# A change to a kernel

A Trainium2 kernel in Tile for eight cores. Each change is traced through the code before it is run; then its result is given, and at the end why.

## The inputs

From the reference program:

~~~python
D_MODEL = 1024
BATCH = 1
SEQ = 1024
DEPTH = 1
HEAD_DIM = 64
FOX_HEADS = 8
DIL_GROUPS = ((128, 1), (512, 4), (2048, 16))
DIL_HEADS_PER_GROUP = 4
DIL_HEADS = DIL_HEADS_PER_GROUP * len(DIL_GROUPS)
D_FF = 4 * D_MODEL
ROPE_THETA = 500000.0
ROPE_DIM = HEAD_DIM // 4
Q_BLOCK = 128
EPS = 1e-6
NEG_INF = -1e30
FOX_W = FOX_HEADS * HEAD_DIM
DIL_W = DIL_HEADS * HEAD_DIM
DIL_OUT_W = DIL_HEADS_PER_GROUP * HEAD_DIM
IN_SPLIT_SIZES = (FOX_W, FOX_W, FOX_W, FOX_HEADS, DIL_W, DIL_W, DIL_W, D_MODEL, D_MODEL)
D_IN = sum(IN_SPLIT_SIZES)
kernel_name = 'hybrid_fox_dilated_gated_block'
_drawn_inputs = setup_float32
def setup_float32(seed: int = 0) -> dict:
    key = jax.random.key(0)
    ks = jax.random.split(key, 12)
    f32 = jnp.float32
    def nrm(k, shape, fan_in):
        return jax.random.normal(k, shape, f32) * (fan_in ** -0.5)
    return {
        'x': jax.random.normal(ks[0], (BATCH, SEQ, D_MODEL), f32),
        'norm_attn_g': 1.0 + 0.02 * jax.random.normal(ks[1], (DEPTH, D_MODEL), f32),
        'w_in': nrm(ks[2], (DEPTH, D_MODEL, D_IN), D_MODEL),
        'b_forget': 2.0 + 0.5 * jax.random.normal(ks[3], (DEPTH, FOX_HEADS), f32),
        'w_branch_a': nrm(ks[4], (DEPTH, FOX_W, D_MODEL), FOX_W),
        'w_branch_b': nrm(ks[5], (DEPTH, DIL_OUT_W, D_MODEL), DIL_OUT_W),
        'w_out': nrm(ks[6], (DEPTH, D_MODEL, D_MODEL), D_MODEL),
        'norm_mlp_g': 1.0 + 0.02 * jax.random.normal(ks[7], (DEPTH, D_MODEL), f32),
        'w_up': nrm(ks[8], (DEPTH, D_MODEL, D_FF), D_MODEL),
        'w_down': nrm(ks[9], (DEPTH, D_FF, D_MODEL), D_FF),
        'norm_final_g': 1.0 + 0.02 * jax.random.normal(ks[10], (D_MODEL,), f32),
    }
def setup_float32(seed=0):
    import zlib
    import numpy as np
    out = dict(_drawn_inputs(seed))
    spreads = {}
    factors = {'norm_attn_g': 6.822, 'norm_mlp_g': 8.932, 'norm_final_g': 8.483}
    for name, (base, spread) in spreads.items():
        noise = np.random.default_rng([zlib.crc32(name.encode()), seed]).standard_normal(out[name].shape)
        drawn = base * np.exp(spread * noise) if base else spread * noise
        out[name] = __import__('jax').numpy.asarray(drawn.astype(out[name].dtype))
    for name, factor in factors.items():
        out[name] = (out[name] * factor).astype(out[name].dtype)
    return out
def setup_inputs():
    return {k: jnp.asarray(v).astype(jnp.bfloat16) for k, v in setup_float32(0).items()}
~~~

## The kernel

This version passes the check below.

~~~python
import numpy as np
import concourse.bass as bass
from concourse import mybir
F32 = mybir.dt.float32
BF16 = mybir.dt.bfloat16
F16 = mybir.dt.float16
ACT = mybir.ActivationFunctionType
ALU = mybir.AluOpType
AX = mybir.AxisListType
NEG = -1.0e30
EPS = 1e-6
NW = 15
GROUPS = [list(range(8))]
def input_shard_spec():
    return {}
def _np_bf16():
    import ml_dtypes
    return ml_dtypes.bfloat16
def _tables():
    i = np.arange(128)
    tau = np.where(i < 64, 2 * i, 2 * (i - 64) + 1)
    m = np.arange(128)
    out = {}
    out["ident"] = np.eye(128)
    ok = tau[None, :] <= tau[:, None]
    out["fS"] = np.where(ok, 0, NEG)
    out["fT"] = np.where(ok.T, 0, NEG)
    d = m[:, None] - m[None, :]
    g2 = [np.where((d % 8 == 0) & (d + 128 * j >= 0), 0, NEG) for j in (3, 2, 1, 0)]
    g1 = [np.where((d % 2 == 0) & (d + 128 * j >= 0) & (d + 128 * j <= 256), 0, NEG) for j in (0, 1, 2)]
    MS, MT = [], []
    for p in range(2):
        g0 = {}
        for e in (-1, 0, 1):
            diff = (2 * m + p)[:, None] - (128 * e + tau)[None, :]
            g0[e] = np.where((diff >= 0) & (diff <= 128), 0, NEG)
        blocks = g2 + [g0[0], g0[1], g1[0], g1[1], g0[-1], g1[2]]
        MS.append(np.concatenate(blocks, 1))
        MT.append(np.concatenate([b.T for b in blocks], 1))
    out["MS"] = np.stack(MS)
    out["MT"] = np.stack(MT)
    inv = np.power(np.float32(500000.0), -np.arange(8, dtype=np.float32) * 2.0 / 16)
    def cs(t):
        a = (t.astype(np.float32)[..., None] * inv).astype(np.float32)
        c, s_ = np.cos(a), np.sin(a)
        return np.concatenate([c, c, s_, s_], -1).astype(np.float32)
    ropeA = cs(128 * np.arange(8)[None, :] + tau[:, None]).reshape(128, 256)
    ropeB = np.stack([cs(2 * (128 * np.arange(4)[None, :] + m[:, None]) + p).reshape(128, 128) for p in range(2)])
    tri = (tau[:, None] <= tau[None, :]).astype(np.float32)
    return out, np.concatenate([tri, np.ones((128, 128), np.float32), ropeA], 1), ropeB
def kernel(tc, ins, outs):
    nc = tc.nc
    x = ins["x"]
    w_in = ins["w_in"][0].rearrange("(k p) c -> p k c", p=128)
    wa_d = ins["w_branch_a"][0].rearrange("(k p) c -> p k c", p=128)
    wb_d = ins["w_branch_b"][0].rearrange("(k p) c -> p k c", p=128)
    wo_d = ins["w_out"][0].rearrange("(k p) c -> p k c", p=128)
    wu_d = ins["w_up"][0].rearrange("(k p) c -> p k c", p=128)
    wd_d = ins["w_down"][0].rearrange("(k p) c -> p k c", p=128)
    out = outs[0]
    bf = _np_bf16()
    tabs, tri_np, ropeB_np = _tables()
    inl = {k: nc.inline_tensor(np.ascontiguousarray(v.astype(bf)), name="tb_" + k) for k, v in tabs.items()}
    inl_tri = nc.inline_tensor(np.ascontiguousarray(tri_np.astype(np.float32)), name="tb_tri")
    inl_rb = nc.inline_tensor(np.ascontiguousarray(ropeB_np), name="tb_ropeb")
    from contextlib import ExitStack
    st = ExitStack()
    with st:
        cst = st.enter_context(tc.sbuf_pool(name="cst", bufs=1))
        wk = st.enter_context(tc.sbuf_pool(name="wk", bufs=1))
        w8 = st.enter_context(tc.sbuf_pool(name="w8", bufs=NW))
        ps = st.enter_context(tc.psum_pool(name="ps", bufs=2))
        def P(name, shape=(128, 512), dt=F32):
            return ps.tile(list(shape), dt, name=name, tag="p", bufs=6)
        def PO(name, shape=(128, 512), dt=F32):
            return ps.tile(list(shape), dt, name=name, tag="po", bufs=2)
        def slot(name, shape, dt=BF16):
            return w8.tile(list(shape), dt, name=name, tag="w")
        ld = nc.sync.dma_start
        xt = []
        def load_x(R):
            t = xs_[R // 4][:, R % 4, :]
            xv = x[0, R * 128:(R + 1) * 128, :].rearrange("(i w) d -> w i d", w=2)
            for w in range(2):
                ld(out=t[w * 64:(w + 1) * 64, :], in_=xv[w])
            xt.append(t)
        nc.scalar.preload_act_table_set("natural_log_exp_and_others")
        xs_ = [slot("xA", [128, 4, 1024]), slot("xB", [128, 4, 1024])]
        load_x(0)
        g1v = cst.tile([128, 8], BF16, name="g1v")
        ld(out=g1v[:], in_=ins["norm_attn_g"][0].rearrange("(k p) -> p k", p=128))
        ident = cst.tile([128, 128], BF16, name="ident")
        ld(out=ident[:], in_=inl["ident"][:, :])
        load_x(1)
        pid = nc.sync.partition_id()
        par = pid % 2
        hj = pid // 2
        f64 = pid * 64
        j64 = hj * 64
        QB, KB, VB = 1544, 2312, 3080
        GA = 3848
        WA = slot("WA", [128, 8, 336])
        WB = slot("WB", [128, 8, 448])
        def lw(t, c, off, n=64):
            ld(out=t[:, :, c:c + n], in_=w_in[:, :, bass.ds(off, n)], allow_slow_non_contiguous=True)
        lw(WA, 0, j64 + VB)
        lw(WA, 64, f64 + 1024)
        lw(WA, 128, j64 + KB)
        lw(WA, 192, pid + 1536, 1)
        bfor = cst.tile([128, 1], BF16, name="bfor")
        ld(out=bfor[:], in_=ins["b_forget"][0:1, bass.ds(pid, 1)].to_broadcast([128, 1]))
        load_x(2)
        load_x(3)
        lw(WA, 208, f64)
        lw(WA, 272, f64 + 512)
        load_x(4)
        load_x(5)
        hTa = slot("hTa", [128, 4, 1024], F16)
        hTb = slot("hTb", [128, 4, 1024], F16)
        hown = slot("hown", [128, 8, 512], F16)
        def hk(k):
            return (hTa if k < 4 else hTb)[:, k % 4, :]
        idh = cst.tile([128, 128], F16, name="idh")
        nc.vector.tensor_copy(idh[:], ident[:])
        nhalf = cst.tile([128, 1], F32, name="nhalf")
        nc.vector.memset(nhalf[:], -0.5)
        qf = cst.tile([128, 1024], F16, name="qf")
        kf = cst.tile([128, 1024], F16, name="kf")
        qD = cst.tile([128, 3, 512], F16, name="qD")
        k0 = cst.tile([128, 1024], F16, name="k0")
        k1 = cst.tile([128, 512], F16, name="k1")
        k2 = cst.tile([128, 512], F16, name="k2")
        aA = cst.tile([128, 8, 216], F16, name="aA")
        aB = cst.tile([128, 4, 450], F16, name="aB")
        F4 = cst.tile([128, 8, 4], F16, name="F4")
        xrA = wk.tile([128, 8, 16], F32, name="xrA")
        xrB = wk.tile([128, 4, 5, 16], F32, name="xrB")
        zf = wk.tile([128, 8], F32, name="zf")
        one8 = wk.tile([128, 8], F32, name="one8")
        G = nc.gpsimd
        def memsets(i):
            if i == 0:
                G.memset(aA[:].rearrange("p r (a c) -> p r a c", a=3)[:, :, 0:2, 64:65], 1.0)
                G.memset(aB[:, :, 384:385], 1.0)
                G.memset(aB[:, :, 449:450], 1.0)
                G.memset(F4[:, :, 0:1], 64.0)
                G.memset(one8[:], 1.0)
            elif i == 1:
                G.memset(qf[64:128, :], 0.0)
            elif i == 2:
                G.memset(qf[64:68, :], 64.0)
            elif i == 3:
                G.memset(qf[64:65, :], 0.0)
            elif i == 4:
                G.memset(kf[64:128, :], 0.0)
            elif i == 5:
                G.memset(k0[64:128, :], 0.0)
                G.memset(k0[64:65, :], 64.0)
            elif i == 6:
                for t in (k1, k2):
                    G.memset(t[64:128, :], 0.0)
                    G.memset(t[64:65, :], 64.0)
            else:
                G.memset(qD[64:128], 0.0)
        wd = []
        def load_wd(i):
            n_, c = i // 4, i % 4
            t = slot("wd%d" % i, [128, 8, 512])
            ld(out=t[:], in_=wd_d[:, c * 8:(c + 1) * 8, n_ * 512:(n_ + 1) * 512])
            wd.append(t)
        def norm_tile(R):
            t = xt[R]
            ss = wk.tile([128, 1], F32, name="ss", tag="ss", bufs=4)
            junk = wk.tile([128, 1024], BF16, name="junk", tag="junk", bufs=2)
            nc.scalar.activation(junk[:], t[:], ACT.Square, accum_out=ss[:])
            r = wk.tile([128, 1], F32, name="rs", tag="rs", bufs=4)
            nc.vector.tensor_scalar(ss[:], ss[:], 1.0 / 1024, EPS, ALU.mult, ALU.add)
            G.tensor_tensor(r[:], ss[:], nhalf[:], ALU.pow)
            dg = wk.tile([128, 128], F16, name="dg", tag="dg", bufs=3)
            nc.vector.tensor_scalar(dg[:], ident[:], r[:], None, ALU.mult)
            pa, pb = P("pxa", (128, 4, 128)), P("pxb", (128, 4, 128))
            for k in range(8):
                nc.tensor.matmul((pa if k < 4 else pb)[:, k % 4, :], t[:, k * 128:(k + 1) * 128], dg[:], start=True, stop=True)
            cols = slice(R * 128, (R + 1) * 128)
            nc.vector.tensor_tensor(hTa[:, :, cols], pa[:], g1v[:, 0:4].unsqueeze(2).to_broadcast([128, 4, 128]), ALU.mult)
            nc.scalar.activation(hTb[:, 3, cols], pb[:, 3, :], ACT.Copy, scale=g1f[:, 7:8])
            nc.vector.tensor_tensor(hTb[:, 0:3, cols], pb[:, 0:3, :], g1v[:, 4:7].unsqueeze(2).to_broadcast([128, 3, 128]), ALU.mult)
            G.tensor_copy(hown[:, 0:4, R * 64:(R + 1) * 64], hTa[:, :, bass.ds(pv * 64 + R * 128, 64)])
            G.tensor_copy(hown[:, 4:8, R * 64:(R + 1) * 64], hTb[:, :, bass.ds(pv * 64 + R * 128, 64)])
        g1f = cst.tile([128, 8], F32, name="g1f")
        nc.vector.tensor_copy(g1f[:], g1v[:])
        def projA(R):
            pA = P("pA")
            for k in range(8):
                nc.tensor.matmul(pA[:, 0:193], hk(k)[:, R * 128:(R + 1) * 128], WA[:, k, 0:193], start=(k == 0), stop=(k == 7))
            nc.scalar.copy(aA[:, R, :].rearrange("p (a c) -> p a c", a=3)[:, :, 0:64], pA[:, 0:192].rearrange("p (a c) -> p a c", a=3))
            nc.vector.tensor_copy(xrA[:, R, :], pA[:, 128:144])
            nc.vector.tensor_scalar(zf[:, R:R + 1], pA[:, 192:193], bfor[:], None, ALU.add)
        def projQK(h):
            pq = P("pq")
            for k in range(8):
                nc.tensor.matmul(pq[:], WA[:, k, 208:336], hk(k)[:, h * 512:(h + 1) * 512], start=(k == 0), stop=(k == 7))
            nc.scalar.mul(qf[0:64, h * 512:(h + 1) * 512], pq[0:64, :], 0.125)
            nc.vector.tensor_copy(kf[0:64, h * 512:(h + 1) * 512], pq[64:128, :])
        for i, o_ in enumerate((QB, QB + 256, QB + 512, KB + 256, KB + 512, VB + 256, VB + 512)):
            lw(WB, i * 64, j64 + o_)
        load_x(6)
        load_x(7)
        pv = nc.gpsimd.partition_id() % 2
        rB = cst.tile([128, 4, 32], F32, name="rB")
        ld(out=rB[:].rearrange("p a b -> p (a b)"), in_=inl_rb[bass.ds(par, 1), :, :].rearrange("o p c -> (o p) c"))
        tri = cst.tile([128, 512], F32, name="tri")
        ld(out=tri[:], in_=inl_tri[:, :])
        def rope(xr, cos, sin, o1, o2, shp, nm, lo, hi):
            A_ = wk.tile(shp, F32, name="rpA" + nm)
            B_ = wk.tile(shp, F32, name="rpB" + nm)
            G.tensor_tensor(A_[:], xr, cos, ALU.mult)
            G.tensor_tensor(B_[:], xr, sin, ALU.mult)
            G.tensor_tensor(o1, lo(A_), hi(B_), ALU.subtract)
            G.tensor_tensor(o2, hi(A_), lo(B_), ALU.add)
        def projB(b):
            pB = [None]
            def part(k0_, k1_):
                if k0_ == 0:
                    pB[0] = P("pB")
                for k in range(k0_, k1_):
                    nc.tensor.matmul(pB[0][:, 0:448], hown[:, k, b * 128:(b + 1) * 128], WB[:, k, :], start=(k == 0), stop=(k == 7))
                if k1_ == 8:
                    nc.scalar.copy(aB[:, b, 0:384], pB[0][:, 0:384])
                    nc.vector.tensor_copy(aB[:, b, 385:449], pB[0][:, 384:448])
                    nc.vector.tensor_copy(xrB[:, b], pB[0][:, 0:320].rearrange("p (h d) -> p h d", d=64)[:, :, 0:16])
                    qk = aB[:, b, 0:320].rearrange("p (h d) -> p h d", d=64)
                    rope(xrB[:, b], rB[:, b, 0:16].unsqueeze(1).to_broadcast([128, 5, 16]),
                         rB[:, b, 16:32].unsqueeze(1).to_broadcast([128, 5, 16]),
                         qk[:, :, 0:8], qk[:, :, 8:16], [128, 5, 16], "b", lambda t: t[:, :, 0:8], lambda t: t[:, :, 8:16])
            return [lambda: part(0, 4), lambda: part(4, 8)]
        fillB = [projB(b) for b in range(4)]
        for R in range(8):
            norm_tile(R)
            memsets(R)
            if R >= 1:
                projA(R - 1)
            if R == 4:
                projQK(0)
            if R >= 6:
                for f in fillB[R - 6]:
                    f()
        fS = cst.tile([128, 128], BF16, name="fS")
        fT = cst.tile([128, 128], BF16, name="fT")
        ld(out=fS[:], in_=inl["fS"][:, :])
        ld(out=fT[:], in_=inl["fT"][:, :])
        MS = cst.tile([128, 1280], BF16, name="MS")
        MT = cst.tile([128, 1280], BF16, name="MT")
        ld(out=MS[:], in_=inl["MS"][bass.ds(par, 1), :, :].rearrange("o p c -> (o p) c"))
        ld(out=MT[:], in_=inl["MT"][bass.ds(par, 1), :, :].rearrange("o p c -> (o p) c"))
        wgb = slot("wgb", [128, 4096])
        wg = wgb[:, 0:2048].rearrange("p (k c) -> p k c", c=256)
        wb = wgb[:, 2048:4096].rearrange("p (k c) -> p k c", c=1024)
        for i in range(2):
            ld(out=wg[:, :, i * 128:(i + 1) * 128], in_=w_in[:, :, bass.ds(pid * 128 + (GA + i * 1024), 128)])
        xo = cst.tile([128, 1024], BF16, name="xo")
        xv = x[0, bass.ds(pid * 128, 128), :].rearrange("(i w) d -> w i d", w=2)
        for w in range(2):
            ld(out=xo[w * 64:(w + 1) * 64, :], in_=xv[w])
        wa = slot("wa", [128, 4, 1024])
        ld(out=wa[:], in_=wa_d)
        ld(out=wb, in_=wb_d)
        wo = []
        for n_ in range(2):
            t = slot("wo%d" % n_, [128, 8, 512])
            ld(out=t[:], in_=wo_d[:, :, n_ * 512:(n_ + 1) * 512])
            wo.append(t)
        g2v = cst.tile([128, 8], BF16, name="g2v")
        ld(out=g2v[:], in_=ins["norm_mlp_g"][0].rearrange("(k p) -> p k", p=128))
        gfv = cst.tile([128, 1024], BF16, name="gfv")
        ld(out=gfv[:], in_=ins["norm_final_g"][:].unsqueeze(0).to_broadcast([128, 1024]))
        wu = []
        def load_wu(c):
            t = slot("wu%d" % c, [128, 8, 512])
            ld(out=t[:], in_=wu_d[:, :, c * 512:(c + 1) * 512])
            wu.append(t)
        for c in range(4):
            load_wu(c)
        projA(7)
        az = wk.tile([128, 8], F32, name="az")
        nc.vector.tensor_scalar(az[:], zf[:], -1.0, None, ALU.mult)
        nc.vector.tensor_tensor(az[:], az[:], zf[:], ALU.min)
        nc.scalar.activation(az[:], az[:], ACT.Exp)
        nc.scalar.activation(az[:], az[:], ACT.Ln, bias=1.0)
        nc.scalar.preload_act_table_set("exp_and_others")
        lf = wk.tile([128, 8], F32, name="lf")
        nc.vector.scalar_tensor_tensor(lf[:], zf[:], 0.0, az[:], ALU.min, ALU.subtract)
        cs = wk.tile([128, 8], F32, name="cs")
        nc.vector.tensor_tensor_scan(cs[:], one8[:], lf[:], 0.0, ALU.mult, ALU.add)
        nc.vector.tensor_tensor(cs[:], cs[:], lf[:], ALU.subtract)
        for f in fillB[2]:
            f()
        projQK(1)
        load_wu(4)
        load_wu(5)
        load_wu(6)
        pF = PO("pF")
        nc.tensor.matmul(pF[:, 0:8], tri[:, 0:128], lf[:], start=True, stop=False)
        nc.tensor.matmul(pF[:, 0:8], tri[:, 128:256], cs[:], start=False, stop=True)
        nF = wk.tile([128, 8], F32, name="nF")
        nc.vector.tensor_scalar(nF[:], pF[:, 0:8], -1.0 / 64, None, ALU.mult)
        for i in range(3):
            nc.vector.tensor_copy(F4[:, :, 1 + i], nF[:])
            if i < 2:
                nc.vector.tensor_tensor(nF[:], nF[:], F4[:, :, 1 + i], ALU.subtract)
        for f in fillB[3]:
            f()
        for h in range(2):
            pr = P("pr")
            for b in range(4):
                nc.tensor.matmul(pr[64:68, b * 128:(b + 1) * 128], F4[:, h * 4 + b, :], idh[:], start=True, stop=True)
            (nc.scalar.copy if h else nc.vector.tensor_copy)(kf[64:68, h * 512:(h + 1) * 512], pr[64:68, :])
        rA = tri[:, 256:512].rearrange("p (r c) -> p r c", c=32)
        rope(xrA[:], rA[:, :, 0:16], rA[:, :, 16:32], aA[:, :, 144:152], aA[:, :, 152:160], [128, 8, 16], "a",
             lambda t: t[:, :, 0:8], lambda t: t[:, :, 8:16])
        fill = []
        def trK0():
            pt0 = P("pt0", (128, 1024), F16)
            for R in range(8):
                nc.tensor.transpose(pt0[0:64, R * 128:(R + 1) * 128], aA[:, R, 144:208], idh[:])
            nc.scalar.copy(k0[0:64, :], pt0[0:64, :])
        def trB1():
            pt1 = P("pt1", (128, 1024), F16)
            for b in range(4):
                nc.tensor.transpose(pt1[:, b * 128:(b + 1) * 128], aB[:, b, 0:128], idh[:])
                nc.tensor.transpose(pt1[:, 512 + b * 128:512 + (b + 1) * 128], aB[:, b, 128:256], idh[:])
            nc.scalar.mul(qD[0:64, 0, :], pt1[0:64, 0:512], 0.125)
            nc.vector.tensor_scalar(qD[0:64, 1, :], pt1[64:128, 0:512], 0.125, None, ALU.mult)
            nc.scalar.mul(qD[0:64, 2, :], pt1[0:64, 512:1024], 0.125)
            nc.vector.tensor_copy(k1[0:64, :], pt1[64:128, 512:1024])
        def trB2():
            pt2 = P("pt2", (128, 1024), F16)
            for b in range(4):
                nc.tensor.transpose(pt2[0:64, b * 128:(b + 1) * 128], aB[:, b, 256:320], idh[:])
            nc.vector.tensor_copy(k2[0:64, :], pt2[0:64, 0:512])
        gS = cst.tile([128, 8, 256], F16, name="gS")
        def gates(a, h):
            pg = [None]
            def part(k0_, k1_):
                if k0_ == 0:
                    pg[0] = P("pg")
                for k in range(k0_, k1_):
                    nc.tensor.matmul(pg[0][:], wg[:, k, a * 128:(a + 1) * 128], hk(k)[:, h * 512:(h + 1) * 512], start=(k == 0), stop=(k == 7))
                if k1_ == 8:
                    nc.scalar.activation(gS[:, h * 4:h * 4 + 4, a * 128:(a + 1) * 128], pg[0][:].rearrange("p (s t) -> p s t", s=4), ACT.Tanh, scale=0.5)
            return [lambda: part(0, 4), lambda: part(4, 8)]
        for a in range(2):
            for h in range(2):
                fill += gates(a, h)
        def run_fill(n):
            for _ in range(min(n, len(fill))):
                fill.pop(0)()
        po_cur = {}
        oF = cst.tile([64, 1024], BF16, name="oF")
        oD = cst.tile([64, 512], BF16, name="oD")
        def put_mrow(mx, q_ap, ncol):
            negm = wk.tile([128, 1], F16, name="negm", tag="negm", bufs=4)
            if ncol == 1:
                nc.vector.tensor_scalar(negm[:], mx[:, 0:1], -1.0 / 64, None, ALU.mult)
            elif ncol == 2:
                nc.vector.tensor_scalar(negm[:], mx[:, 0:1], mx[:, 1:2], -1.0 / 64, ALU.max, ALU.mult)
            else:
                nc.vector.tensor_scalar(mx[:, 0:1], mx[:, 0:1], mx[:, 1:2], None, ALU.max)
                nc.vector.tensor_scalar(negm[:], mx[:, 0:1], mx[:, 2:3], -1.0 / 64, ALU.max, ALU.mult)
            return negm
        class Fox:
            def __init__(self, b):
                self.b = b
            def s(self):
                b = self.b
                n = 128 * (b + 1)
                mx = wk.tile([128, 4], F32, name="mx", tag="mx", bufs=4)
                nb_ = 0
                for c0 in range(0, n, 512):
                    w_ = min(512, n - c0)
                    t = P("sf")
                    last = c0 + w_ == n
                    nc.tensor.matmul(t[:, 0:w_], qf[:, b * 128:(b + 1) * 128], kf[:, c0:c0 + w_], start=True, stop=not last)
                    if last:
                        nc.tensor.matmul(t[:, w_ - 128:w_], ident[:], fS[:], start=False, stop=True)
                    nc.vector.reduce_max(mx[:, nb_:nb_ + 1], t[:, 0:w_], axis=AX.X)
                    nb_ += 1
                self.negm = put_mrow(mx, None, nb_)
            def m(self):
                pm = P("pm")
                nc.tensor.matmul(pm[64:65, 0:128], self.negm[:], idh[:], start=True, stop=True)
                nc.scalar.copy(qf[64:65, self.b * 128:(self.b + 1) * 128], pm[64:65, 0:128])
            def t(self):
                b = self.b
                self.p = []
                for c0 in range(0, b + 1, 4):
                    e = min(c0 + 4, b + 1)
                    t = P("sTf")
                    for kt in range(c0, e):
                        o_ = t[:, (kt - c0) * 128:(kt - c0 + 1) * 128]
                        nc.tensor.matmul(o_, kf[:, kt * 128:(kt + 1) * 128], qf[:, b * 128:(b + 1) * 128], start=True, stop=kt != b)
                        if kt == b:
                            nc.tensor.matmul(o_, ident[:], fT[:], start=False, stop=True)
                    pT = wk.tile([128, 512], BF16, name="pT", tag="pT", bufs=8)
                    nc.scalar.activation(pT[:, 0:(e - c0) * 128], t[:, 0:(e - c0) * 128], ACT.Exp)
                    self.p.append(pT)
            def v(self):
                b = self.b
                po = PO("poF", (128, 65))
                for kt in range(b + 1):
                    nc.tensor.matmul(po[:], self.p[kt // 4][:, (kt % 4) * 128:(kt % 4 + 1) * 128], aA[:, kt, 72:137],
                                     start=(kt == 0), stop=(kt == b))
                fin_o(po, oF[:, b * 128:(b + 1) * 128])
        def fin_o(po, dst):
            rc = wk.tile([128, 1], F32, name="rc1", tag="rc1", bufs=4)
            nc.vector.reciprocal(rc[:], po[:, 64:65])
            ot = wk.tile([128, 64], BF16, name="ot", tag="ot", bufs=4)
            nc.vector.tensor_scalar(ot[:], po[:, 0:64], rc[:], None, ALU.mult)
            pt = P("pto", (128, 1024), BF16)
            nc.tensor.transpose(pt[0:64, 0:128], ot[:], ident[:])
            nc.vector.tensor_copy(dst, pt[0:64, 0:128])
        class Dil:
            def __init__(self, b):
                self.b = b
                g2 = [(k2, (b - j) * 128, 2, aB[:, b - j, 385:450]) for j in range(b, -1, -1)]
                g0 = {e: (k0, (2 * b + e) * 128, 0, aA[:, 2 * b + e, 0:65]) for e in (-1, 0, 1) if 2 * b + e >= 0}
                g1 = {j: (k1, (b - j) * 128, 1, aB[:, b - j, 320:385]) for j in range(min(b, 2) + 1)}
                it = g2 + [g0[0], g0[1], g1[0]]
                if b >= 1:
                    it += [g1[1], g0[-1]]
                if b >= 2:
                    it += [g1[2]]
                self.it = it
                self.m0 = (3 - b) * 128
            def chunks(self):
                for c0 in range(0, len(self.it), 4):
                    yield c0, self.it[c0:c0 + 4]
            def s(self):
                b = self.b
                mx = wk.tile([128, 4], F32, name="mx", tag="mx", bufs=4)
                nb_ = 0
                for c0, its in self.chunks():
                    t = P("sd")
                    w_ = 128 * len(its)
                    for i, (kk, ko, g, vv) in enumerate(its):
                        nc.tensor.matmul(t[:, i * 128:(i + 1) * 128], qD[:, g, b * 128:(b + 1) * 128], kk[:, ko:ko + 128], start=True, stop=True)
                    jk = wk.tile([128, 512], BF16, name="jk", tag="junk", bufs=2)
                    nc.vector.tensor_tensor_reduce(jk[:, 0:w_], t[:, 0:w_], MS[:, self.m0 + c0 * 128:self.m0 + c0 * 128 + w_], 1.0, -3.0e38,
                                                   ALU.add, ALU.max, accum_out=mx[:, nb_:nb_ + 1])
                    nb_ += 1
                self.negm = put_mrow(mx, None, nb_)
            def m(self):
                pm = P("pmD")
                nc.tensor.matmul(pm[64:65, 0:128], self.negm[:], idh[:], start=True, stop=True)
                nc.scalar.copy(qD[64:65, :, self.b * 128:(self.b + 1) * 128], pm[64:65, 0:128].unsqueeze(1).to_broadcast([1, 3, 128]))
            def t(self):
                b = self.b
                self.p = []
                for c0, its in self.chunks():
                    t = P("sTd")
                    w_ = 128 * len(its)
                    for i, (kk, ko, g, vv) in enumerate(its):
                        mo = self.m0 + (c0 + i) * 128
                        nc.tensor.matmul(t[:, i * 128:(i + 1) * 128], kk[:, ko:ko + 128], qD[:, g, b * 128:(b + 1) * 128],
                                         start=True, stop=False)
                        nc.tensor.matmul(t[:, i * 128:(i + 1) * 128], ident[:], MT[:, mo:mo + 128], start=False, stop=True)
                    pT = wk.tile([128, 512], BF16, name="pT", tag="pT", bufs=8)
                    nc.scalar.activation(pT[:, 0:w_], t[:, 0:w_], ACT.Exp)
                    self.p.append(pT)
            def v(self):
                b = self.b
                po = PO("poD", (128, 65))
                n = len(self.it)
                for i, (kk, ko, g, vv) in enumerate(self.it):
                    nc.tensor.matmul(po[:], self.p[i // 4][:, (i % 4) * 128:(i % 4 + 1) * 128], vv, start=(i == 0), stop=(i == n - 1))
                fin_o(po, oD[:, b * 128:(b + 1) * 128])
        def a2a(dst, src):
            with tc.collective(replica_groups=GROUPS, shared_outs=[dst], sems=1) as cc:
                (recv,) = cc.sems
                cc.remote_dma_broadcast_einops(dst, src, remote_sem=recv, rearrange="R p S f -> S p R f")
                cc.wait_inc(recv, 16, acquire=[dst])
        gR = cst.tile([128, 8, 256], F16, name="gR")
        rF = cst.tile([64, 8, 128], BF16, name="rF")
        rD = cst.tile([64, 8, 64], BF16, name="rD")
        trK0()
        trB1()
        trB2()
        items = [Fox(b) for b in range(8)] + [Dil(b) for b in (3, 2, 1, 0)]
        N_ = len(items)
        sent_g = [False]
        for i in range(N_ + 3):
            if i < N_:
                items[i].s()
            if 2 <= i < N_ + 2:
                items[i - 2].t()
            if 1 <= i < N_ + 1:
                run_fill(1)
                items[i - 1].m()
            if 3 <= i:
                items[i - 3].v()
            run_fill(1)
            if i == 10:
                a2a(rF[:], oF[:].rearrange("p (s f) -> p s f", s=8))
            if not fill and not sent_g[0]:
                sent_g[0] = True
                a2a(gR[:], gS[:])
        a2a(rD[:], oD[:].rearrange("p (s f) -> p s f", s=8))
        run_fill(99)
        load_wu(7)
        for i in range(3):
            load_wd(i)
        pkF = wk.tile([128, 4, 128], BF16, name="pkF")
        rFv = rF[:].rearrange("p (i a) f -> p i a f", a=2)
        nc.scalar.copy(pkF[0:64], rFv[:, :, 0])
        nc.vector.tensor_copy(pkF[64:128], rFv[:, :, 1])
        m1 = wk.tile([128, 8, 128], F32, name="m1", tag="f4", bufs=2)
        mixT = wk.tile([128, 8, 128], BF16, name="mixT", tag="xt", bufs=3)
        ya = []
        for h in range(2):
            t = P("ya", (128, 4, 128))
            for r in range(4):
                c = (h * 4 + r) * 128
                for k in range(4):
                    nc.tensor.matmul(t[:, r, :], wa[:, k, c:c + 128], pkF[:, k, :], start=(k == 0), stop=(k == 3))
            hs = slice(h * 4, h * 4 + 4)
            nc.vector.scalar_tensor_tensor(m1[:, hs], gR[:, hs, 0:128], 1.0, t[:], ALU.add, ALU.mult)
        pkD = wk.tile([128, 2, 128], BF16, name="pkD")
        rDv = rD[:].rearrange("p (i a w) f -> p i a w f", a=2, w=2)
        pkDv = pkD[:].rearrange("p i (w f) -> p i w f", w=2)
        for i in range(2):
            nc.scalar.copy(pkDv[0:64, i], rDv[:, i, 0])
            nc.vector.tensor_copy(pkDv[64:128, i], rDv[:, i, 1])
        m2 = wk.tile([128, 8, 128], F32, name="m2", tag="f4", bufs=2)
        for h in range(2):
            t = P("yb", (128, 4, 128))
            for r in range(4):
                c = (h * 4 + r) * 128
                for k in range(2):
                    nc.tensor.matmul(t[:, r, :], wb[:, k, c:c + 128], pkD[:, k, :], start=(k == 0), stop=(k == 1))
            hs = slice(h * 4, h * 4 + 4)
            nc.vector.scalar_tensor_tensor(m2[:, hs], gR[:, hs, 128:256], 1.0, t[:], ALU.add, ALU.mult)
            nc.vector.tensor_tensor(mixT[:, hs], m1[:, hs], m2[:, hs], ALU.add)
        load_wd(3)
        id2 = cst.tile([128, 128], BF16, name="id2")
        nc.vector.tensor_scalar(id2[:], ident[:], 2.0, None, ALU.mult)
        x1g = wk.tile([128, 8, 128], BF16, name="x1g", tag="xt", bufs=3)
        x1h = wk.tile([128, 8, 128], F16, name="x1h", tag="xt", bufs=3)
        pos = [PO("pw", (128, 4, 128)) for _ in range(2)]
        for r in range(8):
            t = pos[r // 4]
            nc.tensor.matmul(t[:, r % 4, :], xo[:, r * 128:(r + 1) * 128], id2[:], start=True, stop=False)
            for k in range(8):
                nc.tensor.matmul(t[:, r % 4, :], wo[r // 4][:, k, (r % 4) * 128:(r % 4 + 1) * 128], mixT[:, k, :], start=False, stop=(k == 7))
        g2h = cst.tile([128, 8], F32, name="g2h")
        nc.vector.tensor_scalar(g2h[:], g2v[:], 0.5, None, ALU.mult)
        for h in range(2):
            hs = slice(h * 4, h * 4 + 4)
            nc.vector.tensor_tensor(x1g[:, hs], pos[h][:], g2h[:, hs].unsqueeze(2).to_broadcast([128, 4, 128]), ALU.mult)
            nc.scalar.mul(x1h[:, hs], pos[h][:], 0.5)
        for i in range(4, 7):
            load_wd(i)
        uT = slot("uT", [128, 32, 128])
        x1t = wk.tile([128, 1024], F32, name="x1t", tag="f4", bufs=2)
        ss2 = wk.tile([128, 1], F32, name="ss2")
        r2 = wk.tile([128, 1], F32, name="r2")
        for c in range(8):
            pu = P("pu", (128, 4, 128))
            for f in range(4):
                for k in range(8):
                    nc.tensor.matmul(pu[:, f, :], wu[c][:, k, f * 128:(f + 1) * 128], x1g[:, k, :], start=(k == 0), stop=(k == 7))
            ur = wk.tile([128, 4, 128], F32, name="ur", tag="rc", bufs=2)
            nc.scalar.activation(ur[:], pu[:], ACT.Relu)
            nc.vector.tensor_tensor(uT[:, c * 4:c * 4 + 4, :], ur[:], ur[:], ALU.mult)
            if c == 1:
                load_wd(7)
                pt = P("ptx", (128, 1024), F16)
                for r in range(8):
                    nc.tensor.transpose(pt[:, r * 128:(r + 1) * 128], x1h[:, r, :], idh[:])
                nc.vector.tensor_copy(x1t[:], pt[:])
                junk = wk.tile([128, 1024], BF16, name="junk", tag="junk", bufs=2)
                nc.scalar.activation(junk[:], x1t[:], ACT.Square, accum_out=ss2[:])
                nc.vector.tensor_scalar(ss2[:], ss2[:], 1.0 / 1024, EPS, ALU.mult, ALU.add)
                nc.vector.reciprocal(r2[:], ss2[:])
        ally0 = slot("ally0", [128, 8, 512])
        ally1 = slot("ally1", [128, 8, 512])
        rall = cst.tile([128, 8, 1], F32, name="rall")
        ss3 = wk.tile([128, 3], F32, name="ss3")
        r3 = wk.tile([128, 1], F32, name="r3")
        sd = wk.tile([128, 1024], BF16, name="sd", tag="xt", bufs=3)
        x2 = wk.tile([128, 1024], F32, name="x2", tag="f4", bufs=2)
        pieces = [(0, 512), (512, 256), (768, 256)]
        dsts = [ally0[:], ally1[:].rearrange("p r c -> p (r c)")[:, 0:2048].rearrange("p (r c) -> p r c", r=8),
                ally1[:].rearrange("p r c -> p (r c)")[:, 2048:4096].rearrange("p (r c) -> p r c", r=8)]
        with tc.collective(replica_groups=GROUPS, shared_outs=[ally0[:], ally1[:], rall[:]], sems=4) as cc:
            sems = cc.sems
            for j, (c0, w_) in enumerate(pieces):
                pd = P("pd")
                for f in range(32):
                    t = wd[(c0 // 512) * 4 + f // 8]
                    nc.tensor.matmul(pd[:, 0:w_], uT[:, f, :], t[:, f % 8, c0 % 512:c0 % 512 + w_], start=(f == 0), stop=(f == 31))
                nc.vector.scalar_tensor_tensor(x2[:, c0:c0 + w_], pd[:, 0:w_], r2[:], x1t[:, c0:c0 + w_], ALU.mult, ALU.add)
                junk = wk.tile([128, 1024], BF16, name="junk", tag="junk", bufs=2)
                nc.scalar.activation(junk[:, 0:w_], x2[:, c0:c0 + w_], ACT.Square, accum_out=ss3[:, j:j + 1])
                nc.vector.tensor_tensor(sd[:, c0:c0 + w_], x2[:, c0:c0 + w_], gfv[:, c0:c0 + w_], ALU.mult)
                if j == 2:
                    nc.vector.tensor_scalar(ss3[:, 0:1], ss3[:, 0:1], ss3[:, 1:2], ss3[:, 2:3], ALU.add, ALU.add)
                    nc.vector.tensor_scalar(ss3[:, 0:1], ss3[:, 0:1], 1.0 / 1024, EPS, ALU.mult, ALU.add)
                    G.tensor_tensor(r3[:], ss3[:, 0:1], nhalf[:], ALU.pow)
                cc.remote_dma_broadcast_einops(dsts[j], sd[:, c0:c0 + w_], remote_sem=sems[j], repeat="R p f -> S p R f")
            cc.remote_dma_broadcast_einops(rall[:], r3[:], remote_sem=sems[3], repeat="R p f -> S p R f")
            for j in range(3):
                cc.wait_inc(sems[j], 16, acquire=[dsts[j]])
            cc.wait_inc(sems[3], 16, acquire=[rall[:]])
        ov = out[0].rearrange("(s i w) d -> w i s d", i=64, w=2)
        ys = [slot("y0", [128, 4, 1024]), slot("y1", [128, 4, 1024])]
        for R in range(8):
            y = ys[R // 4][:, R % 4, :]
            rs = rall[:, R, :]
            nc.vector.tensor_scalar(y[:, 0:512], ally0[:, R, :], rs, None, ALU.mult)
            nc.scalar.activation(y[:, 512:768], dsts[1][:, R, :], ACT.Copy, scale=rs)
            nc.scalar.activation(y[:, 768:1024], dsts[2][:, R, :], ACT.Copy, scale=rs)
            if R % 2 == 1:
                for w in range(2):
                    ld(out=ov[w][:, R - 1:R + 1, :], in_=ys[R // 4][w * 64:(w + 1) * 64, R % 4 - 1:R % 4 + 1, :])
~~~

## The check

Each version is built for the chip and then run in the instruction-level simulator with its race detector on. The run must end, and the outputs must be finite and agree with the reference within bounds. A version can fail by a data race, a semaphore race, a deadlock, NaN or inf, wrong values, a read of memory that it has not written, or a refusal by the build. The simulator fills memory that was never written with NaN and refuses most reads of bytes that still belong to an earlier tile. Tile gives a tile its slot at its first write; tiles of one tag take their slots in the order in which the code first writes them, while other ready work may be reordered; a deadlock over slots is found when the kernel is built.

## Change 1, to the kernel above

~~~diff
--- before.py
+++ after.py
@@ -77,21 +77,23 @@
         def slot(name, shape, dt=BF16):
             return w8.tile(list(shape), dt, name=name, tag="w")
         ld = nc.sync.dma_start
+        st.enter_context(tc.manual_schedule())
         xt = []
-        def load_x(R):
-            t = xs_[R // 4][:, R % 4, :]
-            xv = x[0, R * 128:(R + 1) * 128, :].rearrange("(i w) d -> w i d", w=2)
+        def load_x(R, n=1):
+            xv = x[0, R * 128:(R + n) * 128, :].rearrange("(r i w) d -> w i r d", w=2, i=64)
             for w in range(2):
-                ld(out=t[w * 64:(w + 1) * 64, :], in_=xv[w])
-            xt.append(t)
+                ld(out=xs_[R // 4][w * 64:(w + 1) * 64, R % 4:R % 4 + n, :], in_=xv[w])
+            for q in range(R, R + n):
+                xt.append(xs_[q // 4][:, q % 4, :])
         nc.scalar.preload_act_table_set("natural_log_exp_and_others")
         xs_ = [slot("xA", [128, 4, 1024]), slot("xB", [128, 4, 1024])]
         load_x(0)
+        ident = cst.tile([128, 128], BF16, name="ident")
+        ld(out=ident[:], in_=inl["ident"][:, :])
         g1v = cst.tile([128, 8], BF16, name="g1v")
         ld(out=g1v[:], in_=ins["norm_attn_g"][0].rearrange("(k p) -> p k", p=128))
-        ident = cst.tile([128, 128], BF16, name="ident")
-        ld(out=ident[:], in_=inl["ident"][:, :])
         load_x(1)
+        load_x(2, 2)
         pid = nc.sync.partition_id()
         par = pid % 2
         hj = pid // 2
@@ -109,12 +111,10 @@
         lw(WA, 192, pid + 1536, 1)
         bfor = cst.tile([128, 1], BF16, name="bfor")
         ld(out=bfor[:], in_=ins["b_forget"][0:1, bass.ds(pid, 1)].to_broadcast([128, 1]))
-        load_x(2)
-        load_x(3)
         lw(WA, 208, f64)
         lw(WA, 272, f64 + 512)
-        load_x(4)
-        load_x(5)
+        load_x(4, 2)
+        load_x(6, 2)
         hTa = slot("hTa", [128, 4, 1024], F16)
         hTb = slot("hTb", [128, 4, 1024], F16)
         hown = slot("hown", [128, 8, 512], F16)
@@ -133,7 +133,7 @@
         aA = cst.tile([128, 8, 216], F16, name="aA")
         aB = cst.tile([128, 4, 450], F16, name="aB")
         F4 = cst.tile([128, 8, 4], F16, name="F4")
-        xrA = wk.tile([128, 8, 16], F32, name="xrA")
+        xrA = wk.tile([128, 8, 65], F32, name="xrA")
         xrB = wk.tile([128, 4, 5, 16], F32, name="xrB")
         zf = wk.tile([128, 8], F32, name="zf")
         one8 = wk.tile([128, 8], F32, name="one8")
@@ -168,23 +168,27 @@
             t = slot("wd%d" % i, [128, 8, 512])
             ld(out=t[:], in_=wd_d[:, c * 8:(c + 1) * 8, n_ * 512:(n_ + 1) * 512])
             wd.append(t)
-        def norm_tile(R):
-            t = xt[R]
+        dgs = {}
+        def stats(R):
             ss = wk.tile([128, 1], F32, name="ss", tag="ss", bufs=4)
             junk = wk.tile([128, 1024], BF16, name="junk", tag="junk", bufs=2)
-            nc.scalar.activation(junk[:], t[:], ACT.Square, accum_out=ss[:])
-            r = wk.tile([128, 1], F32, name="rs", tag="rs", bufs=4)
-            nc.vector.tensor_scalar(ss[:], ss[:], 1.0 / 1024, EPS, ALU.mult, ALU.add)
-            G.tensor_tensor(r[:], ss[:], nhalf[:], ALU.pow)
+            nc.scalar.activation(junk[:], xt[R], ACT.Square, accum_out=ss[:])
+            rr = wk.tile([128, 1], F32, name="rs", tag="rs", bufs=4)
+            G.tensor_scalar(ss[:], ss[:], 1.0 / 1024, EPS, ALU.mult, ALU.add)
+            G.tensor_tensor(rr[:], ss[:], nhalf[:], ALU.pow)
             dg = wk.tile([128, 128], F16, name="dg", tag="dg", bufs=3)
-            nc.vector.tensor_scalar(dg[:], ident[:], r[:], None, ALU.mult)
+            G.tensor_scalar(dg[:], ident[:], rr[:], None, ALU.mult)
+            dgs[R] = dg
+        def flip(R):
+            t, dg = xt[R], dgs[R]
             pa, pb = P("pxa", (128, 4, 128)), P("pxb", (128, 4, 128))
             for k in range(8):
                 nc.tensor.matmul((pa if k < 4 else pb)[:, k % 4, :], t[:, k * 128:(k + 1) * 128], dg[:], start=True, stop=True)
             cols = slice(R * 128, (R + 1) * 128)
+            nc.scalar.activation(hTb[:, 3, cols], pb[:, 3, :], ACT.Copy, scale=g1f[:, 7:8])
             nc.vector.tensor_tensor(hTa[:, :, cols], pa[:], g1v[:, 0:4].unsqueeze(2).to_broadcast([128, 4, 128]), ALU.mult)
-            nc.scalar.activation(hTb[:, 3, cols], pb[:, 3, :], ACT.Copy, scale=g1f[:, 7:8])
             nc.vector.tensor_tensor(hTb[:, 0:3, cols], pb[:, 0:3, :], g1v[:, 4:7].unsqueeze(2).to_broadcast([128, 3, 128]), ALU.mult)
+        def owncopy(R):
             G.tensor_copy(hown[:, 0:4, R * 64:(R + 1) * 64], hTa[:, :, bass.ds(pv * 64 + R * 128, 64)])
             G.tensor_copy(hown[:, 4:8, R * 64:(R + 1) * 64], hTb[:, :, bass.ds(pv * 64 + R * 128, 64)])
         g1f = cst.tile([128, 8], F32, name="g1f")
@@ -194,8 +198,7 @@
             for k in range(8):
                 nc.tensor.matmul(pA[:, 0:193], hk(k)[:, R * 128:(R + 1) * 128], WA[:, k, 0:193], start=(k == 0), stop=(k == 7))
             nc.scalar.copy(aA[:, R, :].rearrange("p (a c) -> p a c", a=3)[:, :, 0:64], pA[:, 0:192].rearrange("p (a c) -> p a c", a=3))
-            nc.vector.tensor_copy(xrA[:, R, :], pA[:, 128:144])
-            nc.vector.tensor_scalar(zf[:, R:R + 1], pA[:, 192:193], bfor[:], None, ALU.add)
+            nc.vector.tensor_copy(xrA[:, R, :], pA[:, 128:193])
         def projQK(h):
             pq = P("pq")
             for k in range(8):
@@ -204,8 +207,6 @@
             nc.vector.tensor_copy(kf[0:64, h * 512:(h + 1) * 512], pq[64:128, :])
         for i, o_ in enumerate((QB, QB + 256, QB + 512, KB + 256, KB + 512, VB + 256, VB + 512)):
             lw(WB, i * 64, j64 + o_)
-        load_x(6)
-        load_x(7)
         pv = nc.gpsimd.partition_id() % 2
         rB = cst.tile([128, 4, 32], F32, name="rB")
         ld(out=rB[:].rearrange("p a b -> p (a b)"), in_=inl_rb[bass.ds(par, 1), :, :].rearrange("o p c -> (o p) c"))
@@ -235,16 +236,25 @@
                          qk[:, :, 0:8], qk[:, :, 8:16], [128, 5, 16], "b", lambda t: t[:, :, 0:8], lambda t: t[:, :, 8:16])
             return [lambda: part(0, 4), lambda: part(4, 8)]
         fillB = [projB(b) for b in range(4)]
-        for R in range(8):
-            norm_tile(R)
-            memsets(R)
-            if R >= 1:
-                projA(R - 1)
+        stats(0)
+        stats(1)
+        flip(0)
+        memsets(0)
+        flip(1)
+        for R in range(7):
+            if R + 2 < 8:
+                stats(R + 2)
+            projA(R)
+            if R + 2 < 8:
+                flip(R + 2)
+            owncopy(R)
+            memsets(R + 1)
             if R == 4:
                 projQK(0)
-            if R >= 6:
-                for f in fillB[R - 6]:
+            if R >= 5:
+                for f in fillB[R - 5]:
                     f()
+        owncopy(7)
         fS = cst.tile([128, 128], BF16, name="fS")
         fT = cst.tile([128, 128], BF16, name="fT")
         ld(out=fS[:], in_=inl["fS"][:, :])
@@ -283,6 +293,7 @@
             load_wu(c)
         projA(7)
         az = wk.tile([128, 8], F32, name="az")
+        nc.vector.tensor_scalar(zf[:].unsqueeze(2), xrA[:, :, 64:65], bfor[:], None, ALU.add)
         nc.vector.tensor_scalar(az[:], zf[:], -1.0, None, ALU.mult)
         nc.vector.tensor_tensor(az[:], az[:], zf[:], ALU.min)
         nc.scalar.activation(az[:], az[:], ACT.Exp)
@@ -316,7 +327,7 @@
                 nc.tensor.matmul(pr[64:68, b * 128:(b + 1) * 128], F4[:, h * 4 + b, :], idh[:], start=True, stop=True)
             (nc.scalar.copy if h else nc.vector.tensor_copy)(kf[64:68, h * 512:(h + 1) * 512], pr[64:68, :])
         rA = tri[:, 256:512].rearrange("p (r c) -> p r c", c=32)
-        rope(xrA[:], rA[:, :, 0:16], rA[:, :, 16:32], aA[:, :, 144:152], aA[:, :, 152:160], [128, 8, 16], "a",
+        rope(xrA[:, :, 0:16], rA[:, :, 0:16], rA[:, :, 16:32], aA[:, :, 144:152], aA[:, :, 152:160], [128, 8, 16], "a",
              lambda t: t[:, :, 0:8], lambda t: t[:, :, 8:16])
         fill = []
         def trK0():
@@ -410,15 +421,17 @@
                 for kt in range(b + 1):
                     nc.tensor.matmul(po[:], self.p[kt // 4][:, (kt % 4) * 128:(kt % 4 + 1) * 128], aA[:, kt, 72:137],
                                      start=(kt == 0), stop=(kt == b))
-                fin_o(po, oF[:, b * 128:(b + 1) * 128])
+                self.f = fin_o(po, oF[:, b * 128:(b + 1) * 128])
         def fin_o(po, dst):
             rc = wk.tile([128, 1], F32, name="rc1", tag="rc1", bufs=4)
             nc.vector.reciprocal(rc[:], po[:, 64:65])
             ot = wk.tile([128, 64], BF16, name="ot", tag="ot", bufs=4)
             nc.vector.tensor_scalar(ot[:], po[:, 0:64], rc[:], None, ALU.mult)
-            pt = P("pto", (128, 1024), BF16)
-            nc.tensor.transpose(pt[0:64, 0:128], ot[:], ident[:])
-            nc.vector.tensor_copy(dst, pt[0:64, 0:128])
+            def f():
+                pt = P("pto", (128, 1024), BF16)
+                nc.tensor.transpose(pt[0:64, 0:128], ot[:], ident[:])
+                nc.vector.tensor_copy(dst, pt[0:64, 0:128])
+            return f
         class Dil:
             def __init__(self, b):
                 self.b = b
@@ -473,7 +486,7 @@
                 n = len(self.it)
                 for i, (kk, ko, g, vv) in enumerate(self.it):
                     nc.tensor.matmul(po[:], self.p[i // 4][:, (i % 4) * 128:(i % 4 + 1) * 128], vv, start=(i == 0), stop=(i == n - 1))
-                fin_o(po, oD[:, b * 128:(b + 1) * 128])
+                self.f = fin_o(po, oD[:, b * 128:(b + 1) * 128])
         def a2a(dst, src):
             with tc.collective(replica_groups=GROUPS, shared_outs=[dst], sems=1) as cc:
                 (recv,) = cc.sems
@@ -482,30 +495,28 @@
         gR = cst.tile([128, 8, 256], F16, name="gR")
         rF = cst.tile([64, 8, 128], BF16, name="rF")
         rD = cst.tile([64, 8, 64], BF16, name="rD")
-        trK0()
-        trB1()
-        trB2()
+        fill = [trK0, trB1, trB2] + fill
         items = [Fox(b) for b in range(8)] + [Dil(b) for b in (3, 2, 1, 0)]
         N_ = len(items)
-        sent_g = [False]
-        for i in range(N_ + 3):
+        for i in range(N_ + 4):
             if i < N_:
                 items[i].s()
             if 2 <= i < N_ + 2:
                 items[i - 2].t()
+            if i == 11:
+                a2a(gR[:], gS[:])
+                a2a(rF[:], oF[:].rearrange("p (s f) -> p s f", s=8))
+            run_fill(1)
+            if 4 <= i:
+                items[i - 4].f()
             if 1 <= i < N_ + 1:
-                run_fill(1)
                 items[i - 1].m()
-            if 3 <= i:
+            if 3 <= i < N_ + 3:
                 items[i - 3].v()
             run_fill(1)
-            if i == 10:
-                a2a(rF[:], oF[:].rearrange("p (s f) -> p s f", s=8))
-            if not fill and not sent_g[0]:
-                sent_g[0] = True
-                a2a(gR[:], gS[:])
+            if i == 11:
+                run_fill(99)
         a2a(rD[:], oD[:].rearrange("p (s f) -> p s f", s=8))
-        run_fill(99)
         load_wu(7)
         for i in range(3):
             load_wd(i)
~~~

### Trace

1. Hunks in order.
- `tc.manual_schedule()` is entered after the pools.
- `load_x(R, n)` loads n row tiles with one pair of DMAs into xA/xB (tag "w"), and the loads of `ident`, `g1v` and `x` move.
- `xrA` grows from 16 to 65 columns.
- `norm_tile` splits into `stats`, `flip`, `owncopy`. The scale arithmetic and `dg` move to `G`.
- `projA` copies columns 128:193, and `zf` is formed once, later.
- The R loop runs 0..6 with a lookahead of two.
- `rope` "a" reads `xrA[:, :, 0:16]`.
- `fin_o` returns a closure `f` that holds the transpose (tag "p") and the write of `oF`/`oD`. `v` stores it in `self.f`.
- `trK0`, `trB1`, `trB2` become fill items. The main loop has N_+4 trips, calls `items[i - 4].f()`, and both sends of `gR` and `rF` sit at `i == 11`.

2. `load_x` shapes. For `load_x(2, 2)`, `x[0, 256:512, :]` under "(r i w) d -> w i r d" with i=64 gives r=2, so `xv[w]` is [64, 2, 1024]. The destination `xs_[0][w*64:(w+1)*64, 2:4, :]` is the same shape. `load_x(6, 2)` goes to xB, rows 2:4. The calls 0, 1, (2,2), (4,2), (6,2) append `xt` entries 0..7 in order. Row w*64+i takes token 2i+w, the layout `tau` describes.

3. `stats` on GpSimd. `G.tensor_scalar(ss...)`, `G.tensor_tensor(... ALU.pow)` and `G.tensor_scalar(dg[:], ident[:], rr[:], ...)` have SBUF operands only, so the PSUM ban on that engine is not touched. Their writers are the `accum_out=ss[:]` activation, the `nhalf` memset and the `ident` load, all earlier in code. Each instruction works on the same partitions as its producer, and Tile orders it after that producer.

4. Is `dg` overrun with bufs=3? The order is stats 0, stats 1, flip 0, flip 1, then at R=0 stats 2, projA 0, flip 2. At most two `dg` are live. `ss` and `rs` have four. The last trip that uses them, R=5, runs stats 7 and flip 7. R=6 skips both. No tile is asked for while all its slots wait on later code.

5. Lookahead against readers. `projA(R)` reads hT columns written by `flip(R)`, which came two trips earlier. At R=4, `projQK(0)` needs columns 0:512, that is flips 0..3, done by R=1. At R=5, `fillB[0]` reads `hown` columns 0:128 from owncopy 0 and 1. At R=6, `fillB[1]` needs owncopies 2 and 3. `fillB[2]` and `fillB[3]` follow `owncopy(7)`. Calls `memsets(0)` to `memsets(7)` all still happen: `memsets(0)`, then R+1 for R=0..6. `pv` is assigned before the first `owncopy`.

6. `zf`. `pA[:, 128:193]` has 65 columns, matching `xrA[:, R, :]`. Column 64 is `pA` column 192, the forget logit. After `projA(7)`, all eight rows of `xrA` are written and `zf[:].unsqueeze(2)` is [128, 8, 1], like `xrA[:, :, 64:65]`. The next line reads `zf`, so it is written first. The rope slice has the shape [128, 8, 16] as before.

7. Tag "w" under fixed order. xA, xB, WA, WB, hTa, hTb, hown, wgb, wa, wo0, wo1 and wu0..3 make 15. `load_wu(4)` to `load_wu(6)` come after `projQK(1)`, so xA, xB and WA have had their last reader in the code. wu7 takes WB after `fillB[3]`. wd0..2 take hTa and hTb after the gates, and hown, whose last reader is in `fillB[3]` too. Those readers do not depend on the blocked loads, so no slot cycle shows in the printed lines.

8. Fill count. The list is trK0, trB1, trB2 and eight gate parts, 11 entries. Each trip now runs two: i=0 runs trK0 and trB1, i=1 runs trB2 and the first gate part, i=5 runs the eleventh. Dil items first call `s` at i=8, after `k0`, `qD`, `k1`, `k2` are filled. `gS` is complete by i=5, before its send at i=11.

9. Tags "pT" and "ot" in the loop. At trip i, `t` of item i-2 precedes `v` of item i-3. The widest neighbours are Dil 3 with 10 blocks (3 chunks) and Dil 2 with 4-block chunks: 3+2+2+1+1+1 is 9 blocks, also 3 chunks. Six tiles fit in eight. `ot` lives one trip, with bufs=4.

10. When is `oF` complete? The write is now inside `f`: `nc.vector.tensor_copy(dst, pt[0:64, 0:128])`. Fox(b) is item b, and `if 4 <= i: items[i - 4].f()` runs it at i=b+4. Trip 4 writes columns 0:128, trip 7 writes 384:512, trip 10 (item 6) writes 768:896. Trip 11 runs item 7 and writes 896:1024.

11. Where does the send stand inside trip 11? The order printed is `items[11].s()`, `items[9].t()`, then `if i == 11:` with `a2a(gR[:], gS[:])` and `a2a(rF[:], oF[:]...)`, then `run_fill(1)`, and only after that `items[7].f()`. So the send is traced while the last block of `oF` has no writer behind it. Before the change, `v` of item 7 wrote the block at i=10 and the send at the end of that trip followed it.

12. Can dependency tracking repair the order? Tile derives dependencies from the access history at trace time. A read traced before a write makes that write wait for the read. `f` of Fox 7 thus lands after the send has read the source. Free reordering would keep the same edge, so every schedule has it.

13. What are the bytes? `oF` is a `cst` tile with bufs=1 and a single writer family, the eight `f` calls. No memset covers it, so columns 896:1024 were never written. With `s=8` and f=128 they are shard S=7 of every core's source. The remote copy reads them, and in the simulator they are NaN. On core 7 they reach `rF`, then `pkF`, then the `wa` matmuls.

14. `oD`: Dil items 8..11 run `f` at i=12..15, and range(N_ + 4) ends at 15. The send of `oD` follows the loop. That one is complete.

15. Weighing. The certain fault is the send of `oF` at i=11 ahead of the write of its block 7. It is met as a read of never-written bytes in the remote copy. NaN in the branch output on core 7 is its later consequence, and is the alternative reading. The order is tracked, so a race is not the form. The forecast is a failure by reading unwritten memory.

Verdict before the run: it reads memory that it has not written, or goes out of bounds (chance of passing: 3 in 100).

### Result

The version read memory that it had not written, or went out of bounds.

~~~text
concourse.bass_interp.WorkerFailure: Worker process crashed during simulation: 2 (exit code 1), 3 (exit code 1), 4 (exit code 1), 5 (exit code 1), 7 (exit code 1), 8 (exit code 1)
Worker 2 raised RuntimeError: Attempt to read data for sbuf tensor oF_634 (id: 99) accessed memory that's uninitialized
(The other workers' errors are in this exception's `raised`, and on stderr.)
~~~

## Trying a fix

Steps 10 to 13 found this fault: `oF_634` (id 99), named by worker 2, is the source of the send at `i == 11`, with columns 896:1024 unwritten until `items[7].f()`. Only the `rF` send must move behind that call; `gS` is complete.

~~~diff
--- before.py
+++ after.py
@@ -506,8 +506,9 @@
             if i == 11:
                 a2a(gR[:], gS[:])
-                a2a(rF[:], oF[:].rearrange("p (s f) -> p s f", s=8))
             run_fill(1)
             if 4 <= i:
                 items[i - 4].f()
+            if i == 11:
+                a2a(rF[:], oF[:].rearrange("p (s f) -> p s f", s=8))
             if 1 <= i < N_ + 1:
                 items[i - 1].m()
~~~

At trip 11, `items[7].f()` now writes the eighth block before the send is traced, so the send depends on all eight writes. The two sends keep their order, no tile is added, and `rF` is first read after the loop. What remains is a second fault hidden by the crash, such as a race or a wrong value under the fixed order; the shapes and slot counts recounted in the trace make that the smaller chance. Chance of passing: 88 in 100.

The patched version passed the check.

The run confirms that the `rF` send was placed too early and that no second fault fails this check; the patched version was not run on a chip. The patch cures the fault: the send now reads eight written blocks. It gives up only the placing of both sends side by side, before the fill and `f` of trip 11. `gR` is still sent where the change put it, and `oD` needs no mending.

## Why change 1 failed

The rule comes from the code's order: a send traced before a write does not wait for it, and the later write waits for the read instead.

A chip would be harmed (not run): shard 7 would carry leftover SBUF bytes to core 7 and enter `pkF` and the `wa` products.

The trace in hindsight. Steps 10 to 13 decided it: the trip count of `f`, the position of the send inside trip 11, the direction of the dependency, and the lack of any other writer.

Step 9 is false in its sum: "3+2+2+1+1+1 is 9 blocks". Those terms add to 10; Dil 2 has 3+3+2+1 = 9 blocks (three of `k2`; `g0[0]`, `g0[1]` and `g1[0]`; then two; then `g1[2]`). Its three chunks and the limit of six `pT` tiles stand.

Step 15 put the read of unwritten bytes ahead of NaN on core 7 as the form of the failure. The result bears that out: the simulator refused the read. The trace named no second fault, and the patched version passed.

To carry over. When a tile's last write is deferred into a later pipeline step, recount the trip in which the final block is written and check that every read of that block, such as a send of the whole tile, stands after that call, in the same trip or a later one.
